# A change to a kernel

A Trainium2 kernel in raw Bass. Each change is traced through the code before it is run; then its result is given, and at the end why.

## The inputs

From the reference program:

~~~python
D_MODEL = 1024
BATCH = 1
SEQ = 512
DEPTH = 2
GRID_W = 64
CTX_LEN = 256
MIX_WIDTH = D_MODEL
F_GROUPS = 4
F_CH = MIX_WIDTH // 2 // F_GROUPS
F_WIDTH = F_GROUPS * F_CH
H_DIFF = 4
DH = MIX_WIDTH // 2 // H_DIFF // 2
DV = 2 * DH
QK_WIDTH = H_DIFF * 2 * DH
ATT_WIDTH = H_DIFF * DV
F0 = 0
Q0 = F0 + F_WIDTH
K0 = Q0 + QK_WIDTH
V0 = K0 + QK_WIDTH
G0 = V0 + ATT_WIDTH
EVEN_IN = G0 + MIX_WIDTH
CONV_WIDTH = MIX_WIDTH
CONV_K = 3
ODD_IN = 4 * CONV_WIDTH
N_EVEN = (DEPTH + 1) // 2
N_ODD = DEPTH // 2
ROPE_BASE = 10000.0
Q_BLOCK = 128
EPS = 1e-6
ATTN_SCALE = DH ** -0.5
HEAD_DIM = 64
A_HEADS = 8
A_KV = 2
B_HEADS = 8
B_KV = 2
C_HEADS = 16
D_FF = 2816
WINDOW = 128
NA_KH = 8
NA_KW = 16
ROPE_THETA = 10000.0
EVEN_IN_2 = (A_HEADS + 2 * A_KV + B_HEADS + 2 * B_KV) * HEAD_DIM
EVEN_OUT = (A_HEADS + B_HEADS) * HEAD_DIM
ODD_IN_2 = 3 * C_HEADS * HEAD_DIM
ODD_OUT = C_HEADS * HEAD_DIM
NEG_INF = -1e30
_drawn_inputs = setup_inputs
def setup_inputs(seed=0):
    out = dict(first_inputs(seed))
    for name, value in second_inputs(seed + 1).items():
        if name != "x":
            out[name + "_2"] = value
    return out
def setup_inputs(seed=0):
    import zlib
    import numpy as np
    out = dict(_drawn_inputs(seed))
    spreads = {}
    factors = {'even_q_norm': 8.0,
     'even_k_norm': 8.0,
     'even_lambda_q1': 8.0,
     'even_subln': 6.927,
     'mix_norm_2': 2.692,
     'a_q_norm_2': 8.0,
     'a_k_norm_2': 8.0,
     'b_sink_2': 64.0,
     'c_rel_bias_2': 7.107}
    for name, (base, spread) in spreads.items():
        noise = np.random.default_rng([zlib.crc32(name.encode()), seed]).standard_normal(out[name].shape)
        drawn = base * np.exp(spread * noise) if base else spread * noise
        out[name] = __import__('jax').numpy.asarray(drawn.astype(out[name].dtype))
    for name, factor in factors.items():
        out[name] = (out[name] * factor).astype(out[name].dtype)
    return out
~~~

## The kernel

This version passes the check below. Parts that the changes do not touch are left out, as marked.

~~~python
import math
from contextlib import ExitStack
import concourse.bass as bass
from concourse import mybir
import numpy as np
P = 128
F32 = mybir.dt.float32
F32R = mybir.dt.float32r
ALU = mybir.AluOpType
ACT = mybir.ActivationFunctionType
AX = mybir.AxisListType
D = 1024
TOK = 512
CTX = 256
KEYS = TOK + CTX
DH = 64
DFF = 2816
# ... lines 18 to 21 left out
KT = D // P
JT = DFF // P
GW = 8 * P
RAW = 4
# ... lines 26 to 82 left out
def in_two(ap):
    return ap.rearrange("p (a b) -> p a b", b=P)
def build(nc, wstream, vecs, lams, xt, ctxt, cmat, rope, dft, wmask, nmask, nbias, out):
    with ExitStack() as ctx:
        def sb(name, shape, dt=F32):
            return ctx.enter_context(nc.sbuf_tensor(name, shape, dt))
        def sem(name):
            return ctx.enter_context(nc.semaphore(name))
        raw = sb("raw", [P, RAW, GW])
        w_hi = sb("w_hi", [P, SPLIT, GW], F32R)
        w_lo = sb("w_lo", [P, SPLIT, GW], F32R)
        ar = sb("ar", [P, 30720], F32R)
        x = sb("x", [P, KT, TOK])
        vec = sb("vec", [P, NVEC])
        mat = sb("mat", [P, 5, P])
        rt = sb("rt", [P, 4, TOK])
        tb = sb("tb", [P, 8, TOK])
        nb = sb("nb", [P, 5, TOK])
        par = sb("par", [P, 120])
# ... lines 102 to 107 stand in the diff
        acc, sd, rstd = nb[:, 2, :], nb[:, 3, :], nb[:, 4, :]
        HALF = TOK // 2
        def area(off, a, b):
            return ar[:, off:off + a * b].rearrange("p (a b) -> p a b", a=a)
        def flat(ap):
            return ap.rearrange("p a b -> p (a b)")
# ... lines 114 to 117 left out
        FAB = [[area(22528 + 2048 * b + 1024 * s, 4, 256) for s in range(2)] for b in range(2)]
# ... lines 119 to 123 left out
        PTA = [[area(3072 * b + 1536 * s, 6, 2 * P) for s in range(2)] for b in range(2)]
        YA = [area(6144 + 4096 * s, KT, TOK) for s in range(2)]
        H = [area(4096 * s, KT, TOK) for s in range(2)]
        A_FFN = [area(8192 + JT * TOK * s, JT, TOK) for s in range(2)]
# ... lines 128 to 132 left out
        E_PT = [[area(4096 * b + 2048 * s, 4, TOK) for s in range(2)] for b in range(2)]
        Y2 = [area(22528 + 4096 * s, KT, TOK) for s in range(2)]
        O_V = ar[:, 8192:17408].rearrange("p (z k q c) -> p z k q c", z=18, k=4, q=2)
        O_Y = [[ar[:, 8192 + 1024 * hp + TOK * s:8192 + 1024 * hp + TOK * (s + 1)] for hp in range(KT)] for s in range(2)]
# ... lines 137 to 139 left out
        O_H = [area(17408 + 4096 * s, KT, TOK) for s in range(2)]
        O_P = [tb[:, :, :].rearrange("p a b -> p (a b)")[:, 3 * P * i:3 * P * (i + 1)] for i in range(10)]
        def bias_buffer(hp):
            if hp % 2:
                return nb[:, 0:2, :].rearrange("p a b -> p (a b)")[:, 0:6 * P]
# ... lines 145 to 150 left out
        SUMS_AT = (9, 13, 17, 20)
        def sum0(u):
            return tiny[:, 32 + u:33 + u]
        C_WIN = tb[:, 3, 0:KT * 38].rearrange("p (k c) -> p k c", k=KT)
# ... lines 155 to 161 stand in the diff
            return 2 if v < 14 else 3
        def pair_late(w):
            return [v for v in (w - 3, w - 2) if 0 <= v < 32 and v + late(v) == w]
# ... lines 165 to 182 left out
        VA_BANKS = (0, 1, 2, 4, 5, 3)
# ... lines 184 to 205 left out
        s_ld = {n: sem("loaded_" + n) for n in ("vec", "mat", "x", "ctx", "rope", "rope2", "dft", "dftc", "x2", "wmask", "lams",
# ... lines 207 to 234 left out
        at = {n: sem("attn_" + n) for n in ("s", "mx", "e", "r", "p0", "p", "t", "hi", "lo", "o", "ob", "osq", "oss",
                                            "oln", "ors", "y", "yhi", "ylo", "dg", "oad", "c")}
        bt = {n: sem("attn2_" + n) for n in ("s", "mx", "e", "sink", "r", "p", "t", "hi", "lo", "o", "yhi", "ylo")}
        ct = {n: sem("attn3_" + n) for n in ("s", "mx", "e", "p", "t", "hi", "lo", "o", "yhi", "y0", "ylo", "qk_hi", "bm", "r")}
# ... lines 239 to 245 stand in the diff
                        ("odd_in", 32), ("odd_out", 8), ("ffn0", 52), ("even2", 12), ("even2_out", 8),
                        ("ffn1", 52), ("ffn2", 52), ("odd2_v", 8), ("odd2_qk", 16), ("odd2_out", 8),
                        ("ffn3", 52)]:
            TILE0[name] = tiles
            tiles += n
        FFN_X = {"ffn0": "n2", "ffn1": "n4", "ffn2": "n5", "ffn3": "n7"}
        FFN_NEXT = {"ffn0": "n3", "ffn1": "n5", "ffn2": "n6", "ffn3": "n8"}
# ... lines 253 to 258 stand in the diff
                    return KT if what in ("hi", "lo") else 0
                if k == "n0" and what == "t":
                    return 0
                if what in ("ss", "ln", "rs"):
# ... lines 263 to 268 stand in the diff
        block = ctx.enter_context(nc.Block())
        def xtile(m):
            return x[:, m, :] if isinstance(m, int) else x[:, bass.ds(m, 1), :].rearrange("p o n -> p (o n)")
# ... lines 272 to 318 left out
        def _(pool):
            pool.memset(still[:, :], 0.0).then_inc(s_still, 1)
            pool.wait_ge(s_still, 1)
            def split(g, n, t=0, guard=True, pairs=False, after=None):
                j = n % RAW
                src, hi, lo = raw[:, j, :], weights(0, n, t), weights(1, n, t)
                if pairs:
                    src = axial(src)
                    hi, lo = (w.rearrange("p (h x c) -> p h x c", x=32, c=2) for w in (hi, lo))
# ... lines 328 to 335 left out
            def split_half(g, n, half, nth):
                j, cols = n % RAW, slice(half * TOK, (half + 1) * TOK)
# ... lines 338 to 351 left out
            def split_apart(half):
                cols = slice(half * TOK, (half + 1) * TOK)
# ... lines 354 to 376 left out
            def bias_mask(w):
                hp, j = divmod(w, 4)
# ... lines 379 to 472 left out
        def _(pe):
# ... lines 474 to 478 left out
            def group(bank, n, rhs, ready=None, t=0, kn=KT, k0=0, first=True, last=True,
                      middle=None):
# ... lines 481 to 491 left out
            def side_by_side(many, tile_no, n, rhs, norm, halves=False):
# ... lines 493 to 496 left out
                for k in range(KT // 2):
                    h_ready(norm, "hi")(k)
# ... lines 499 to 516 left out
                            mm = step(i, k, q)
                    mm.then_inc(s_group, 1)
            def sum_squares_late(norm, bank=7):
                pe.wait_ge(ns["acc"], norm0(norm, "acc") + KT - 1)
# ... lines 521 to 531 stand in the diff
                    pe.wait_ge(s_ld["mat"], 16)
                    sum_squares("n0")
                if p == 5:
                    gains = vec[:, VEC["q_g"]:VEC["q_g"] + 4]
# ... lines 536 to 538 left out
                for c in range(4):
                    i, kk = 2 * p + c // 2, c % 2
                    k, q = 2 * (i % 4) + kk, i // 4
                    mm = pe.matmul(pb[32 * c:32 * c + 32, 0, :], C_WIN[:, k, 6 - 2 * q:38 - 2 * q],
                                   ADA0[p % 4][:, c * TOK:(c + 1) * TOK], start=(p == 0),
# ... lines 544 to 549 stand in the diff
                    pe.wait_ge(s_raw[g % RAW], ring_count(g))
                    q = i // 4
                    for kk in range(2):
                        k, c = 2 * (i % 4) + kk, 2 * (i % 2) + kk
# ... lines 554 to 557 left out
            def fold_rows(src, bank):
                for q in range(4):
                    mm = pe.matmul(pb[:, bank, 8 * q:8 * q + 8], src[:, q * P:(q + 1) * P], fold, start=True, stop=True)
                mm.then_inc(s_turned, 1)
# ... lines 562 to 567 stand in the diff
                group(m % 4, SPL0["gate_in"] + m, lambda b, k: HA[b][:, k, 0:TOK],
                      middle=(lambda: sum_squares("n0c", 6, CTX)) if m == 3 else None)
            def by_parity(ap):
                return ap.rearrange("p (h i s) -> p s h i", h=2, s=2)
# ... lines 572 to 583 left out
            def fourier2(g):
# ... lines 585 to 587 left out
                elif g == 0:
                    pe.wait_ge(ns["rs"], norm0("n0c", "rs") + 1)
# ... lines 590 to 676 left out
            def scores_a(u):
# ... lines 678 to 681 left out
                for i, (a, b) in enumerate(PASSES):
                    for n0, n1, bank in ((0, TOK, 4), (TOK, KEYS, 5)):
                        for m in range(2):
                            rows = slice(64 * m, 64 * m + 64)
# ... lines 686 to 789 left out
            for m in range(8):
                bank_free(TILE0["odd_out"] + m)
                group(m % 4, SPL0["odd_out"] + m, lambda b, k: YO[b][:, k, :],
                      (lambda k: pe.wait_ge(ht["ylo"], k + 1)) if m == 0 else None)
            def ffn(name):
                n0, t0, norm, i = SPL0[name], TILE0[name], FFN_X[name], FFN_NUM[name]
# ... lines 796 to 802 stand in the diff
                        group(j, n0 + j, lambda b, k: H[b][:, k, :], None, t * 4)
                with pe.Fori(0, 2) as t:
                    for m in range(4):
                        bank_free(t0 + 44 + m, t * 4)
                        for c in range(3):
                            pe.wait_ge(ft["alo"], JT * i + min(8 * c + 8, JT))
                            group(m, n0 + 44 + 3 * m + c, lambda b, k: A_FFN[b][:, k, :], None, t * 12,
                                  kn=min(8, JT - 8 * c), k0=8 * c, first=(c == 0), last=(c == 2))
# ... lines 811 to 813 left out
            def even2_tile(m):
                bank_free(TILE0["even2"] + m)
                def extras():
                    if m == 1:
                        sum_squares("n3", 5)
                    if 1 <= m <= 10:
                        qk_extra(12 + m - 1)
                group(m % 4, SPL0["even2"] + m, lambda b, k: H[b][:, k, :], h_ready("n3") if m == 0 else None,
                      middle=extras)
# ... lines 823 to 833 left out
            def scores_b(w):
# ... lines 835 to 839 left out
                lo, hi = (0, 4) if g == 0 else (chunks_of(j)[0], chunks_of(j)[-1] + 1)
                for q, (a, b) in enumerate(PASSES):
                    for side in range(2):
                        rows = slice(64 * side, 64 * side + 64)
# ... lines 844 to 848 left out
            def turn_b(w):
                g, i, j = pair_b(w)
                for side in range(2):
                    n = 2 * w + side
                    pe.wait_ge(bt["p"], n + 1)
                    if n >= 3:
                        pe.wait_ge(bt["lo"], n - 2)
# ... lines 856 to 921 left out
            for half in range(2):
                pe.wait_ge(s_ev, TILE0["odd2_v"])
                if half == 1:
                    pe.wait_ge(ns["rs"], norm0("n6", "rs") + 1)
                    pe.wait_ge(s_rcol, 2)
                for i in range(4):
                    n = SPL0["odd2_v"] + 4 * half + i
                    arrived(n)
                    for kk in range(2):
                        k = 2 * i + kk
                        if half == 0:
                            pe.wait_ge(ns["lo"], norm0("n6x", "lo") + k + 1)
# ... lines 934 to 946 left out
            def scores_c(w):
                hp, j = divmod(w, 4)
                if w >= 1:
                    pe.wait_ge(ct["mx"], 2 * w)
                pe.wait_ge(s_ev, TILE0["odd2_qk"] + 2 * hp + 2)
                first, step = NEAR[j]
                qq, kk = O_QK[hp % 2]
                for i, (a, b) in enumerate(PASSES):
                    for side in range(2):
                        rows = slice(64 * side, 64 * side + 64)
                        mm = pe.matmul(in_two(pb[:, C_BANKS[side], 0:2 * P]), qq[a][rows, j * P:(j + 1) * P],
                                       blocks(kk[b][rows, :], first, step), start=(i == 0), stop=(i == 2))
                        if i == 2:
                            mm.then_inc(ct["s"], 1)
            def turn_c(w):
# ... lines 962 to 983 stand in the diff
                mm.then_inc(ct["o"], 1)
            def qk_piece(n):
                m, piece = divmod(n, 4)
                if piece == 0:
                    pe.wait_ge(s_ev, TILE0["odd2_qk"] + (m - 1 if m > 1 else -4))
                    arrived(SPL0["odd2_qk"] + m)
                    if m == 0:
                        pe.wait_ge(ns["lo"], norm0("n6", "lo") + KT)
# ... lines 992 to 997 left out
            def out_c(m, k):
                n = SPL0["odd2_out"] + m
                if k == 0:
                    if m < 2:
                        pe.wait_ge(s_ev, TILE0["odd2_qk"] + 15 + m)
                    else:
                        pe.wait_ge(ct["mx"], 64)
                    arrived(n)
                pe.wait_ge(ct["ylo"], 4 * k + 4)
# ... lines 1007 to 1037 left out
        def _(act):
            act.dma_start(vec[:, :], vecs).then_inc(s_ld["vec"], 16)
            act.dma_start(x[:, :, :], xt).then_inc(s_ld["x"], 16)
            act.dma_start(mat[:, :, :], cmat).then_inc(s_ld["mat"], 16)
# ... lines 1042 to 1130 left out
            def qk_rotate(c, bank):
                out = rotated(c)
                for i in range(4):
                    to, of = 32 * i, 32 * (i ^ 1)
# ... lines 1135 to 1185 left out
            for u in range(23):
# ... lines 1187 to 1189 left out
                if u >= 8 and u % 4 == 0 and u < 21:
                    h = (u - 8) // 4
                    act.wait_ge(at["o"], 2 * h + 2)
                    act.activation(nb[:, 1, :], pb[:, 1, :], ACT.Square).then_inc(at["osq"], 1)
                if u - 1 in SUMS_AT:
                    h = SUMS_AT.index(u - 1)
                    act.wait_ge(at["oss"], h + 1)
                    act.activation(nb[:, 2, :], pb[:, 2, :], ACT.Ln, scale=1.0 / P).then_inc(at["oln"], 1)
                    act.wait_ge(at["oln"], h + 1)
                    act.activation(nb[:, 3, :], nb[:, 2, :], ACT.Exp, scale=-0.5).then_inc(at["ors"], 1)
                if u - 2 in SUMS_AT:
                    h = SUMS_AT.index(u - 2)
                    act.wait_ge(at["y"], h + 1)
                    act.activation(YA[0][:, 4 + h, :], nb[:, 4, :], ACT.Copy).then_inc(at["yhi"], 1)
# ... lines 1204 to 1225 left out
                if 1 <= u < 5:
                    act.activation(YA[0][:, u - 1, :], x[:, u - 1, :], ACT.Copy).then_inc(at["yhi"], 1)
            act.wait_ge(at["ylo"], 8)
# ... lines 1229 to 1231 left out
            def next_norm(norm, m, evacuated):
                act.wait_ge(s_ev, evacuated)
                if norm == "n6":
                    gain = vcol("mix_g", 8 + m)
                    act.activation(inner(H[0][:, m, :]), inner_columns(x[:, m, :]), ACT.Copy, scale=gain)
                    act.activation(edges(H[0][:, m, :]), edge_columns(x[:, m, :]), ACT.Copy, scale=gain)\
                        .then_inc(ns["hi"], 1)
                if norm in LATER:
# ... lines 1240 to 1242 left out
                    act.activation(tile(H[0], m), xtile(m), ACT.Copy, scale=scale).then_inc(ns["hi"], 1)
            def tail(norm, tile0):
                for m in range(8):
                    next_norm(norm, m, tile0 + m + 1)
                    norm_square(norm, m, x[:, m, :])
# ... lines 1248 to 1253 stand in the diff
                    act.wait_ge(ns["t"], norm0(norm, "t") + k + 1)
                    dst, src = H[0][:, k, :], pb[:, 5 + k % 2, :] if norm == "n1" else tb[:, k % 2, :]
                    if permute:
                        dst, src = col_order(O_H[0][:, k, :]), by_column(src)
                    if permute and k == 6:
                        v_rows_hi(0)
                    if shift is None:
                        act.activation(dst, src, ACT.Copy).then_inc(ns["hi"], 1)
                    else:
                        act.activation(dst, src, ACT.Identity, bias=par[:, shift + k:shift + k + 1])\
                            .then_inc(ns["hi"], 1)
            tail("n1", TILE0["even_out"])
            hi_tiles("n1", 56)
            with act.Fori(0, 8) as t:
# ... lines 1268 to 1270 left out
                act.activation(tile(YO[0], t), tb[:, 6, :], ACT.Copy).then_inc(ht["yhi"], 1)
            act.preload_act_table_set(LN_EXP)
            tail("n2", TILE0["odd_out"])
            def ffn(name):
                t0, i, nxt = TILE0[name], FFN_NUM[name], FFN_NEXT[name]
                with act.Fori(0, JT // 2) as t:
                    for j in range(2):
                        act.wait_ge(s_ev, t * 4 + (t0 + 2 * j + 1))
                        act.activation(tb[:, 2 + j, :], tb[:, j, :], ACT.Silu).then_inc(ft["s"], 1)
                        act.wait_ge(ft["a"], t * 2 + (JT * i + j + 1))
# ... lines 1281 to 1306 left out
            def v_hi(i):
                act.wait_ge(s_vt, i + 1)
                act.wait_ge(s_zero, 2 * (i + 1))
                for side in range(2):
                    cols = slice(64 * side, 64 * side + 64)
# ... lines 1312 to 1314 left out
            for w in range(32 + 6):
# ... lines 1316 to 1320 left out
                for v in pair_late(w):
# ... lines 1322 to 1325 left out
                    for side in range(2):
                        n = 2 * v + side
                        act.wait_ge(bt["t"], n + 1)
                        act.activation(E_PT[side][0][:, c0:c0 + cs, j * P:(j + 1) * P],
                                       pb[:, T_BANKS[n % 3], 0:cs * P].rearrange("p (a b) -> p a b", a=cs),
                                       ACT.Copy).then_inc(bt["hi"], 1)
# ... lines 1332 to 1367 left out
            def load_bias(hp):
                act.dma_start(bias_buffer(hp).rearrange("p (h c) -> p h c", h=2),
                              nbias[2 * hp:2 * hp + 2].rearrange("h p c -> p h c")).then_inc(s_nb[hp % 2], 16)
            def qk_hi(m):
                i, w = divmod(m, 2)
                if i >= 2:
                    act.wait_ge(ct["s"], 8 * (i - 1))
                act.wait_ge(s_group, SPL0["odd2_qk"] + m + 1)
                act.activation(O_QK[i % 2][w][0], pb[:, m % 2, :], ACT.Copy, scale=-SCALE if w == 0 else 1.0)\
                    .then_inc(ct["qk_hi"], 1)
# ... lines 1378 to 1381 left out
            for w in range(32 + 5):
                if w % 2 == 1 and (w + 3) // 2 < 16:
                    qk_hi((w + 3) // 2)
                if w >= 6 and w % 2 == 0:
                    half = (w - 6) // 2
                    hp, which = divmod(half, 2)
                    act.wait_ge(ct["o"], 2 * half + 2)
# ... lines 1389 to 1395 stand in the diff
                    for side in range(2):
                        p, col = O_P[2 * (v % 5) + side][:, 0:2 * P], 40 + 2 * (v % 4) + side
                        act.activation(p, p, ACT.Copy, scale=tiny[:, col:col + 1]).then_inc(ct["p"], 1)
                if 2 <= w < 34:
                    v = w - 2
                    j = v % 4
# ... lines 1402 to 1411 stand in the diff
                    for side in range(2):
                        act.wait_ge(ct["mx"], 2 * w + side + 1)
                        p, col = O_P[2 * (w % 5) + side][:, 0:2 * P], 2 * (w % 4) + side
                        act.activation(p, p, ACT.Exp, scale=-1.0, bias=tiny[:, 8 + col:9 + col],
                                       accum_out=tiny[:, 16 + col:17 + col]).then_inc(ct["e"], 1)
                    if j == 3 and hp + 2 < 8:
                        load_bias(hp + 2)
            tail("n7", TILE0["odd2_out"])
            ffn("ffn3")
            for k in range(KT):
                act.wait_ge(ns["t"], norm0("n8", "t") + k + 1)
# ... lines 1423 to 1425 left out
        def _(dve):
# ... lines 1427 to 1431 left out
            def norm_add(norm, k, n=TOK):
                dve.wait_ge(ns["sq"], norm0(norm, "sq") + k + 1)
                if k == 0:
                    dve.tensor_copy(acc[:, 0:n], sq[0][:, 0:n]).then_inc(ns["acc"], 1)
                else:
                    dve.wait_ge(ns["acc"], norm0(norm, "acc") + k)
                    dve.tensor_tensor(acc[:, 0:n], acc[:, 0:n], sq[k % 2][:, 0:n], ALU.add)\
                        .then_inc(ns["acc"], 1)
# ... lines 1440 to 1443 left out
            dve.tensor_scalar(tiny[:, 48:56], vec[:, VEC["sink"]:VEC["sink"] + 8], -1.0, None, ALU.mult).then_inc(s_sinks, 1)
            dve.wait_ge(s_sinks, 1)
            dve.wait_ge(s_ld["x"], 16)
# ... lines 1447 to 1452 stand in the diff
            for k in range(KT):
                dve.tensor_tensor(x[:, k, :], x[:, k, :], rstd, ALU.mult).then_inc(s_xr, 1)
            dve.wait_ge(s_turned, 1)
# ... lines 1456 to 1459 left out
            def modulation(which):
                link(dve.tensor_tensor(by_chunk(par[:, 32 + 8 * which:40 + 8 * which]), both[:, which, 0:2],
                                       by_chunk(vec[:, ada_b:ada_b + 8]), ALU.add))
                link(dve.tensor_tensor(by_chunk(pb[:, 5, 64:72]), both[:, which, 2:4],
                                       by_chunk(vec[:, ada_b + 8:ada_b + 16]), ALU.add))
                dve.scalar_tensor_tensor(par[:, 16 + 8 * which:24 + 8 * which], pb[:, 5, 64:72], 1.0,
                                         vec[:, norm_g:norm_g + 8], ALU.add, ALU.mult).then_inc(s_par, 1)
                dve.wait_ge(s_par, which + 1)
            modulation(0)
            def norm_now(norm, k, src, rs, scale, t_buf):
                if k >= 2:
                    dve.wait_ge(ns["lo"], norm0(norm, "lo") + k - 1)
                dve.scalar_tensor_tensor(t_buf, src, scale, rs, ALU.mult, ALU.mult).then_inc(ns["t"], 1)
            def norm_lo(norm, k, dst_lo, dst_hi, t_buf, shift=None):
                dve.wait_ge(ns["hi"], norm0(norm, "hi") + k + 1)
                if shift is None:
                    dve.wait_ge(ns["t"], norm0(norm, "t") + k + 1)
                    dve.tensor_tensor(dst_lo, t_buf, dst_hi, ALU.subtract).then_inc(ns["lo"], 1)
                else:
                    dve.wait_ge(ns["t"], norm0(norm, "t") + k + 1)
                    dve.scalar_tensor_tensor(dst_lo, t_buf, shift, dst_hi, ALU.add, ALU.subtract)\
                        .then_inc(ns["lo"], 1)
            dve.wait_ge(s_xr, KT)
            def n0_even(k):
                if k >= 2:
                    dve.wait_ge(ns["lo"], k - 1)
                dve.tensor_scalar(pb[:, 2, :], x[:, k, :], par[:, 16 + k:17 + k], par[:, 32 + k:33 + k],
                                  ALU.mult, ALU.add).then_inc(s_even, 1)
            def n0_lo(k):
                dve.wait_ge(s_odd if k % 2 else s_even, k // 2 + 1)
                dve.wait_ge(ns["hi"], k + 1)
                dve.tensor_tensor(HA[1][:, k, 0:TOK], pb[:, 2 + k % 2, :], HA[0][:, k, 0:TOK].bitcast(F32),
                                  ALU.subtract).then_inc(ns["lo"], 1)
# ... lines 1493 to 1504 left out
            dve.wait_ge(ns["ss"], norm0("n0", "ss") + 1)
            for k in range(KT):
                norm_add("n0c", k, CTX)
            dve.wait_ge(ns["rs"], norm0("n0c", "rs") + 1)
# ... lines 1509 to 1524 left out
            for m in range(6):
# ... lines 1526 to 1531 left out
                if 1 <= m < 5:
                    g = m - 1
                    for half in range(2):
                        dve.wait_ge(s_fab_hi, 2 * g + half + 1)
                        dst = [FAB[g % 2][s][:, 2 * half:2 * half + 2, :].rearrange("p a b -> p (a b)")
# ... lines 1537 to 1613 left out
            def v_part_lo(n):
                t = V_ORDER[n]
                bank = VA_BANKS[t]
# ... lines 1617 to 1629 left out
            def turned_lo(v, half):
                cols = slice((v % 2) * P, (v % 2) * P + P)
                dst = [PTA[v // 2 % 2][part][:, 3 * half:3 * half + 3, cols] for part in range(2)]
# ... lines 1633 to 1637 left out
            for u in range(23):
# ... lines 1639 to 1686 left out
                if 2 <= u < 6:
                    dve.wait_ge(at["yhi"], u - 1)
                    dve.tensor_tensor(YA[1][:, u - 2, :], x[:, u - 2, :], YA[0][:, u - 2, :].bitcast(F32),
                                      ALU.subtract).then_inc(at["ylo"], 1)
# ... lines 1691 to 1699 left out
            def update(norm, m, bank, scale, permute=False):
# ... lines 1701 to 1703 left out
                dve.scalar_tensor_tensor(xm, src, scale, xm, ALU.mult, ALU.add).then_inc(s_ev, 1)
            def tail(norm, seg, groups_per_tile, group0, tile0, scale, permute=False, bank0=0, banks=None):
# ... lines 1706 to 1710 left out
                for m in range(8):
                    if norm != "n7" or m == 0:
                        next_update(m)
                    if norm == "n7" and m < KT - 1:
                        next_update(m + 1)
                    if norm == "n6":
                        dve.wait_ge(ns["hi"], norm0("n6x", "hi") + m + 1)
                        dve.wait_ge(s_ev, tile0 + m + 1)
                        hi, gain = H[0][:, m, :].bitcast(F32), vcol("mix_g", 8 + m)
                        dve.scalar_tensor_tensor(inner(H[1][:, m, :]), inner_columns(x[:, m, :]), gain, inner(hi),
                                                 ALU.mult, ALU.subtract)
                        for side in range(2):
                            ins = dve.scalar_tensor_tensor(edges(H[1][:, m, :])[:, side], edge_columns(x[:, m, :])[:, side],
                                                           gain, edges(hi)[:, side], ALU.mult, ALU.subtract)
                        ins.then_inc(ns["lo"], 1)
                    if norm in LATER:
                        gain, i = LATER[norm]
                        dve.wait_ge(ns["hi"], norm0(norm, "hi") + m + 1)
                        dve.wait_ge(s_ev, tile0 + m + 1)
                        dve.scalar_tensor_tensor(H[1][:, m, :], x[:, m, :], vcol(gain, i + m),
                                                 H[0][:, m, :].bitcast(F32), ALU.mult, ALU.subtract)\
                            .then_inc(ns["lo"], 1)
                    if norm == "n7" and m == KT - 2:
                        continue
                    if norm == "n7" and m == KT - 1:
# ... lines 1736 to 1741 stand in the diff
                    dve.tensor_copy(edges(accp), edge_columns(acc)).then_inc(s_accp, 1)
            def norm_tiles(norm, scale, shift=None, permute=False):
                dve.wait_ge(ns["rs"], norm0(norm, "rs") + 1)
                root, t_buf = (pb[:, 4, :], pb[:, 5:7, :]) if norm == "n1" else (rstd, tb[:, 0:2, :])
                for k in range(KT + 1):
                    if k < KT:
                        norm_now(norm, k, x[:, k, :], root, scale(k), t_buf[:, k % 2, :])
                    if k >= 1:
                        q = k - 1
                        lo, hi, t_in = H[1][:, q, :], H[0][:, q, :].bitcast(F32), t_buf[:, q % 2, :]
                        if permute:
                            lo, hi, t_in = col_order(O_H[1][:, q, :]), col_order(O_H[0][:, q, :].bitcast(F32)), \
# ... lines 1754 to 1756 left out
                        norm_lo(norm, q, lo, hi, t_in, None if shift is None else shift(q))
# ... lines 1758 to 1764 left out
            with dve.Fori(0, 8) as t:
# ... lines 1766 to 1787 left out
                dve.wait_ge(ht["yhi"], t + 1)
                dve.tensor_tensor(tile(YO[1], t), tb[:, 6, :], tile(YO[0], t).bitcast(F32), ALU.subtract)\
                    .then_inc(ht["ylo"], 1)
            chain[0] += 8 * LINKS
            tail("n2", "odd_out", 1, SPL0["odd_out"], TILE0["odd_out"], lambda m: par[:, 72 + m:73 + m])
            def ffn(name):
                n0, t0, i = SPL0[name], TILE0[name], FFN_NUM[name]
                dve.wait_ge(ns["rs"], norm0(FFN_X[name], "rs") + 1)
# ... lines 1796 to 1834 left out
            def v_lo(i):
                dve.wait_ge(s_vhi, 6 + 2 * i + 2)
                for side in range(2):
                    cols = slice(64 * side, 64 * side + 64)
# ... lines 1839 to 1847 left out
            for w in range(32 + 6):
# ... lines 1849 to 1879 left out
                for s in half_side(w - 1):
                    if s % 4 == 3:
                        head = s // 4
                        dve.wait_ge(bt["yhi"], head + 1)
                        dve.tensor_tensor(Y2[1][:, head, :], pb[:, 2, :], Y2[0][:, head, :].bitcast(F32),
                                          ALU.subtract).then_inc(bt["ylo"], 1)
                for v in pair_late(w):
                    j = v % 4
                    c0, cs = (0, 4) if v < 16 else (chunks_of(j)[0], len(chunks_of(j)))
                    for side in range(2):
                        n = 2 * v + side
                        dst = [E_PT[side][part][:, c0:c0 + cs, j * P:(j + 1) * P] for part in range(2)]
                        dve.wait_ge(bt["hi"], n + 1)
                        dve.tensor_tensor(dst[1], pb[:, T_BANKS[n % 3], 0:cs * P].rearrange("p (a b) -> p a b", a=cs),
                                          dst[0].bitcast(F32), ALU.subtract).then_inc(bt["lo"], 1)
# ... lines 1895 to 1897 left out
            def v_rows_lo(half):
                for t in range(4):
                    dve.wait_ge(s_vhi, 10 + 4 * half + t + 1)
                    dst = [O_V[:, 8 * half + 2:8 * half + 10, t, s, :] for s in range(2)]
                    dve.scalar_tensor_tensor(dst[1], pb[:, 4 * half + t, :].rearrange("p (z c) -> p z c", z=8),
                                             rcol[:, t:t + 1], dst[0].bitcast(F32), ALU.mult, ALU.subtract)\
# ... lines 1904 to 1906 left out
            def qk_lo(m):
                i, w = divmod(m, 2)
                dve.wait_ge(ct["qk_hi"], m + 1)
                dve.scalar_tensor_tensor(O_QK[i % 2][w][1], pb[:, m % 2, :], -SCALE if w == 0 else 1.0,
                                         O_QK[i % 2][w][0].bitcast(F32), ALU.mult, ALU.subtract)\
# ... lines 1912 to 1914 left out
            for w in range(32 + 5):
                if w % 2 == 1 and (w + 3) // 2 < 16:
                    qk_lo((w + 3) // 2)
                if w >= 6 and w % 2 == 0:
                    half = (w - 6) // 2
                    hp, which = divmod(half, 2)
                    dve.wait_ge(ct["yhi"], 2 * half + 2)
# ... lines 1922 to 1933 stand in the diff
                    n = 2 * P
                    dve.wait_ge(ct["s"], 2 * w + 2)
                    dve.wait_ge(ct["bm"], 2 * w + 2)
                    for side in range(2):
                        p = O_P[2 * (w % 5) + side][:, 0:n]
                        dve.tensor_tensor_reduce(p, pb[:, C_BANKS[side], 0:n], p, 1.0, 3.0e38, ALU.add, ALU.min,
                                                 tiny[:, 8 + c + side:9 + c + side]).then_inc(ct["mx"], 1)
                if 2 <= w < 34:
                    v = w - 2
# ... lines 1943 to 1951 stand in the diff
                    dve.wait_ge(ct["e"], 2 * w + 2)
                    dve.reciprocal(tiny[:, 40 + c:42 + c], tiny[:, 16 + c:18 + c]).then_inc(ct["r"], 1)
            tail("n7", "odd2_out", 1, SPL0["odd2_out"], TILE0["odd2_out"], lambda m: 1.0, permute=True,
                 banks=OUT_BANKS)
            ffn("ffn3")
            dve.wait_ge(ns["rs"], norm0("n8", "rs") + 1)
# ... lines 1958 to 1960 left out
def constants():
    f = np.float32
    ident, ones = np.eye(P, dtype=f), np.ones((P, P), f)
    head = np.kron(np.eye(2, dtype=f), np.ones((DH, DH), f))
# ... lines 1965 to 1970 left out
    cmat = np.stack([ident, ones, head, by_pairs, by_partners], 1)
    pos = np.arange(TOK)
    half = DH // 2
# ... lines 1974 to 1982 left out
    norm = 1.0 / math.sqrt(TOK * P)
# ... lines 1984 to 1999 left out
def kernel(**inputs):
# ... lines 2001 to 2042 left out
    def cols(v):
# ... lines 2044 to 2046 left out
    def rows(v):
# ... lines 2048 to 2077 left out
~~~

## The check

Each version is built for the chip and then run in the instruction-level simulator with its race detector on. The run must end, and the outputs must be finite and agree with the reference within bounds. A version can fail by a data race, a semaphore race, a deadlock, NaN or inf, wrong values, a read of memory that it has not written, or a refusal by the build. The simulator fills memory that was never written with NaN and refuses most reads of bytes that still belong to an earlier tile.

## Change 1, to the kernel above

~~~diff
--- before.py
+++ after.py
@@ -102,6 +102,7 @@
         tiny = sb("tiny", [P, 72])
         still = sb("still", [P, 4])
         c_win = sb("c_win", [P, KT, 40])
+        ones_r = sb("ones_r", [P, P], F32R)
         pb = ctx.enter_context(nc.psum_tensor("pb", [P, 8, 512], F32))
         ident, ones, bones, by_pairs, by_partners = (mat[:, i, :] for i in range(5))
         sq = [nb[:, 0, :], nb[:, 1, :]]
@@ -155,7 +156,9 @@
         S_BANKS = ((0, 1), (4, 5))
         T_BANKS = (3, 6, 7)
         C_BANKS = (4, 5)
-        CT_BANKS = (2, 3, 6)
+        def turn_place(w, side):
+            return pb[:, 2 + w % 2, 2 * P * side:2 * P * side + 2 * P]
+        VALUE_BANKS = (7, 6)
         P_ROWS = ((5, 3), (0, 1), (2, 4), (6, 7))
         SINK = 3 * P
         def late(v):
@@ -239,7 +242,8 @@
         ht = {n: sem("conv_" + n) for n in ("s", "yhi", "ylo")}
         ft = {n: sem("ffn_" + n) for n in ("s", "a", "ahi", "alo")}
         NORMS = ["n0", "n0c", "n1", "n2", "n3", "n4", "n5", "n6x", "n6", "n7", "n8"]
-        ns = {n: sem(f"norm_{n}") for n in ("sq", "acc", "ss", "ln", "rs", "t", "hi", "lo")}
+        ns = {n: sem(f"norm_{n}") for n in ("sq", "acc", "ss", "ln", "rs", "t", "hi", "lo", "ah", "al")}
+        s_ones = sem("ones_rounded")
         s_out = sem("stored")
         TILE0, tiles = {}, 0
         for name, n in [("gate_in", 8), ("fourier", 4), ("k", 4), ("q", 4), ("v", 4), ("even_out", 8),
@@ -253,6 +257,8 @@
         FFN_NUM = {"ffn0": 0, "ffn1": 1, "ffn2": 2, "ffn3": 3}
         LATER = {"n2": ("ffn1_g", 0), "n3": ("mix_g", 0), "n4": ("ffn2_g", 0), "n5": ("ffn1_g", 8), "n6x": ("mix_g", 8), "n7": ("ffn2_g", 8)}
         LAST_SQUARE = ("n1", "n8")
+        TWO_PASS = ("n2", "n4", "n5", "n7")
+        acc_parts = [A_FFN[s][:, JT - 1, :] for s in range(2)]
         def norm0(norm, what):
             def of(k):
                 if k == "n6x":
@@ -263,6 +269,8 @@
                     return 1
                 if what == "acc" and k in LAST_SQUARE:
                     return KT - 1
+                if what in ("ah", "al"):
+                    return 1 if k in TWO_PASS else 0
                 return 0 if (what == "t" and k in LATER) else KT
             return sum(of(k) for k in NORMS[:NORMS.index(norm)])
         accp, rcol = nb[:, 0, :], tiny[:, 52:56]
@@ -521,11 +529,19 @@
                 pe.matmul(pb[:, bank, :], ones, acc, start=True, stop=False)
                 pe.wait_ge(ns["sq"], norm0(norm, "sq") + KT)
                 pe.matmul(pb[:, bank, :], ones, sq[(KT - 1) % 2], start=False, stop=True).then_inc(ns["ss"], 1)
+            def sum_squares_twice(norm, bank=7):
+                pe.wait_ge(ns["ah"], norm0(norm, "ah") + 1)
+                pe.wait_ge(s_ones, 1)
+                pe.matmul(pb[:, bank, :], ones_r[:, :], acc_parts[0], start=True, stop=False)
+                pe.wait_ge(ns["al"], norm0(norm, "al") + 1)
+                pe.matmul(pb[:, bank, :], ones_r[:, :], acc_parts[1], start=False, stop=True).then_inc(ns["ss"], 1)
             def sum_squares(norm, bank=7, n=TOK):
                 pe.wait_ge(ns["acc"], norm0(norm, "acc") + KT)
                 pe.matmul(pb[:, bank, 0:n], ones, acc[:, 0:n], start=True, stop=True).then_inc(ns["ss"], 1)
             def h_ready(norm, part="lo"):
                 return lambda k: pe.wait_ge(ns[part], norm0(norm, part) + k + 1)
+            def between(n):
+                pe.matmul(pb[:, 6, 0:n], ones, flat(mat[:, 0:4, :])[:, 0:n], start=True, stop=True)
             pe.wait_ge(s_csil, 1)
             for p in range(COUNT["ada0"] // 2):
                 if p == 3:
@@ -544,6 +560,10 @@
                                    stop=(p == COUNT["ada0"] // 2 - 1))
                     if kk == 1:
                         mm.then_inc(s_ada, 1)
+                if p in (5, 6):
+                    between(TOK)
+                if p == 7:
+                    between(TOK // 2)
             def ada_pair(u):
                 for i in (2 * u, 2 * u + 1):
                     g = RAW0["ada1"] + i
@@ -562,6 +582,7 @@
             pe.wait_ge(s_row, 1)
             pe.wait_ge(s_fold, 1)
             fold_rows(tb[:, 2, :], 4)
+            between(TOK)
             side_by_side(2, TILE0["gate_in"], SPL0["gate_in"], lambda b, k: HA[b][:, k, 0:TOK], "n0", halves=True)
             for m in range(2, 8):
                 bank_free(TILE0["gate_in"] + m)
@@ -796,7 +817,7 @@
                 for j in range(4):
                     bank_free(t0 + j)
                     group(j, n0 + j, lambda b, k: H[b][:, k, :], h_ready(norm) if j == 0 else None,
-                          middle=(lambda: sum_squares(norm)) if j == 1 else None)
+                          middle=(lambda: sum_squares_twice(norm)) if j == 2 else None)
                 with pe.Fori(1, JT // 2) as t:
                     for j in range(4):
                         bank_free(t0 + j, t * 4)
@@ -962,22 +983,22 @@
                 for side in range(2):
                     n = 2 * w + side
                     pe.wait_ge(ct["p"], n + 1)
-                    if n >= 3:
-                        pe.wait_ge(ct["lo"], n - 2)
+                    if side == 0 and w >= 2:
+                        pe.wait_ge(ct["lo"], 2 * (w - 2) + 2)
                     for c in range(2):
                         to = 1 - c if w % 4 == 0 else c
-                        mm = pe.transpose(pb[:, CT_BANKS[n % 3], to * P:(to + 1) * P],
+                        mm = pe.transpose(turn_place(w, side)[:, to * P:(to + 1) * P],
                                           O_P[2 * (w % 5) + side][:, c * P:(c + 1) * P], ident)
                     mm.then_inc(ct["t"], 1)
             def values_c(half, side):
                 hp, which = divmod(half, 2)
                 pe.wait_ge(ct["lo"], 4 * half + 2 + side + 1)
-                if side == 0 and half >= 1:
-                    pe.wait_ge(ct["ylo"], 2 * half)
+                if side == 0 and half >= 2:
+                    pe.wait_ge(ct["ylo"], 2 * (half - 1))
                 for c, (k, q0, q1) in enumerate(NEAR_VALUES[which]):
                     o0 = 2 * P * side + (q0 - 2 * which) * P
                     for b in range(2):
-                        mm = pe.matmul(pb[:, 7, o0:o0 + (q1 - q0) * P],
+                        mm = pe.matmul(pb[:, VALUE_BANKS[half % 2], o0:o0 + (q1 - q0) * P],
                                        O_V[:, 2 * hp + 2 + side, k, :, :].rearrange("p q c -> p (q c)"),
                                        O_PT[side][b][:, k, q0 * P:q1 * P], start=(c == 0 and b == 0),
                                        stop=(c == 2 and b == 1))
@@ -1248,6 +1269,9 @@
                 if norm == "n1":
                     norm_rstd(norm, 3, dst=pb[:, 4, :])
                 elif norm != "n3":
+                    if norm in TWO_PASS:
+                        act.wait_ge(ns["acc"], norm0(norm, "acc") + KT)
+                        act.activation(acc_parts[0], acc, ACT.Copy).then_inc(ns["ah"], 1)
                     norm_rstd(norm)
             def hi_tiles(norm, shift=None, permute=False):
                 for k in range(KT):
@@ -1389,7 +1413,7 @@
                     for side in range(2):
                         rows = slice(64 * side, 64 * side + 64)
                         act.activation(O_Y[0][hp][rows, 2 * P * which:2 * P * (which + 1)],
-                                       pb[0:64, 7, 2 * P * side:2 * P * (side + 1)], ACT.Copy).then_inc(ct["yhi"], 1)
+                                       pb[0:64, VALUE_BANKS[half % 2], 2 * P * side:2 * P * (side + 1)], ACT.Copy).then_inc(ct["yhi"], 1)
                 if 1 <= w < 33:
                     v = w - 1
                     act.wait_ge(ct["r"], v + 1)
@@ -1402,10 +1426,9 @@
                     if v % 2 == 0 and v >= 4:
                         act.wait_ge(ct["o"], 2 * (v // 2 - 1))
                     for side in range(2):
-                        n = 2 * v + side
-                        act.wait_ge(ct["t"], n + 1)
+                        act.wait_ge(ct["t"], 2 * v + 2)
                         act.activation(O_PT[side][0][:, NEAR_CHUNKS[j], j * P:(j + 1) * P],
-                                       in_two(pb[:, CT_BANKS[n % 3], 0:2 * P]),
+                                       in_two(turn_place(v, side)),
                                        ACT.Copy).then_inc(ct["hi"], 1)
                 if w < 32:
                     hp, j = divmod(w, 4)
@@ -1447,6 +1470,7 @@
             for k in range(KT):
                 norm_add("n0", k)
             dve.wait_ge(s_ld["mat"], 16)
+            dve.tensor_copy(ones_r[:, :], ones).then_inc(s_ones, 1)
             dve.tensor_reduce(fold, ident.rearrange("p (c q) -> p q c", c=4)[:, 0:8, :], AX.X, ALU.add)\
                 .then_inc(s_fold, 1)
             dve.wait_ge(ns["rs"], 1)
@@ -1736,6 +1760,9 @@
                         norm_add(norm, KT - 2)
                     if m < KT - 1 or norm not in LAST_SQUARE:
                         norm_add(norm, m)
+                if norm in TWO_PASS:
+                    dve.wait_ge(ns["ah"], norm0(norm, "ah") + 1)
+                    dve.tensor_tensor(acc_parts[1], acc, acc_parts[0].bitcast(F32), ALU.subtract).then_inc(ns["al"], 1)
                 if norm == "n6":
                     dve.wait_ge(ns["acc"], norm0("n6", "acc") + KT)
                     dve.tensor_copy(inner(accp), inner_columns(acc))
@@ -1922,12 +1949,12 @@
                     cols = slice(2 * P * which, 2 * P * (which + 1))
                     for side in range(2):
                         rows = slice(64 * side, 64 * side + 64)
-                        dve.tensor_tensor(nb[rows, 2, 0:2 * P], pb[0:64, 7, 2 * P * side:2 * P * (side + 1)],
+                        dve.tensor_tensor(nb[rows, 2, 0:2 * P], pb[0:64, VALUE_BANKS[half % 2], 2 * P * side:2 * P * (side + 1)],
                                           O_Y[0][hp][rows, cols].bitcast(F32), ALU.subtract).then_inc(ct["y0"], 1)
                     for side in range(2):
                         rows = slice(64 * side, 64 * side + 64)
                         dve.wait_ge(ct["y0"], 2 * half + side + 1)
-                        dve.tensor_tensor(O_Y[1][hp][rows, cols], pb[64:128, 7, 2 * P * side:2 * P * (side + 1)],
+                        dve.tensor_tensor(O_Y[1][hp][rows, cols], pb[64:128, VALUE_BANKS[half % 2], 2 * P * side:2 * P * (side + 1)],
                                           nb[rows, 2, 0:2 * P], ALU.add).then_inc(ct["ylo"], 1)
                 if w < 32:
                     j, c = w % 4, 2 * (w % 4)
@@ -1943,9 +1970,8 @@
                     j = v % 4
                     for side in range(2):
                         dst = [O_PT[side][part][:, NEAR_CHUNKS[j], j * P:(j + 1) * P] for part in range(2)]
-                        n = 2 * v + side
-                        dve.wait_ge(ct["hi"], n + 1)
-                        dve.tensor_tensor(dst[1], in_two(pb[:, CT_BANKS[n % 3], 0:2 * P]),
+                        dve.wait_ge(ct["hi"], 2 * v + 2)
+                        dve.tensor_tensor(dst[1], in_two(turn_place(v, side)),
                                           dst[0].bitcast(F32), ALU.subtract).then_inc(ct["lo"], 1)
                 if w < 32:
                     c = 2 * (w % 4)
~~~

### Trace

1. Hunks in order.
 - `ones_r`: new SBUF tensor, [128,128] F32R, 512 bytes per partition.
 - `CT_BANKS` (2,3,6) goes; `turn_place(w, side)` gives bank 2+w%2, columns 256*side to +256. `VALUE_BANKS=(7,6)` is new.
 - `ns` gains "ah" and "al"; `s_ones` is new. `TWO_PASS`, `acc_parts` (last slot of each A_FFN part) and two lines of `norm0` are new.
 - PE: `sum_squares_twice` and `between` (bank 6) are new, with calls at p=5,6,7 and after `fold_rows`. `ffn` takes its norm sum in group j=2 instead of j=1.
 - PE: `turn_c` and `values_c` change places and waits.
 - ACT: an `acc` copy in `tail`; the bank in yhi; the wait and place in hi.
 - DVE: the `ones_r` copy, the `acc_parts[1]` subtract, the bank in y0/ylo, the wait and place in lo.

2. Space. The printed tensors other than `vec`, `w_hi` and `w_lo` add to 16384+122880+16384+2560+8192+16384+10240+480+288+16+1280 = 195088 bytes. Each SPLIT step costs 8192. SPLIT and NVEC are on left-out lines. With SPLIT=2 the sum is 211472, then `vec`, then 512 new bytes, against about 212,800 usable. The new version fits if NVEC is at most about 200. The total cannot be formed, so this remains a small open risk.

3. `turn_c` banks. w=0 writes bank 2, columns 0..255 and 256..511; w=1 bank 3; w=2 bank 2 again; w=31 bank 3. Could PE write side 1 while ACT reads side 0 of the same bank? ACT now has `act.wait_ge(ct["t"], 2 * v + 2)`, which needs both sides transposed. Could DVE read side 0 while ACT reads side 1? The Trainium skill's PSUM page says two engines in one bank × quadrant collide even on disjoint columns. DVE has `dve.wait_ge(ct["hi"], 2 * v + 2)`, so both ACT copies are done. Closed on both.

4. Reuse of the turn bank. At w=2, `pe.wait_ge(ct["lo"], 2 * (w - 2) + 2)` asks for 2, so both subtracts of w=0 are complete; at w=16 it asks for 30, and at w=31 for 60. DVE's lo follows ACT's hi, so both readers are covered. Side 1 writes without a further wait, into the same bank that has just been freed. The old side-0 wait was `ct["lo"]` at n-2 = 2w-2, the same number, so no longer chain appears. ACT waiting for both sides cannot cycle: t of side 1 needs only `ct["p"]` 2w+2, which ACT issues one iteration earlier.

5. `values_c`. Half 0 uses bank 7, half 1 bank 6, half 2 bank 7. The wait at half 2 is `ct["ylo"]` 2, at half 15 it is 28. Two increments per half make 2*(half-1) the completion of halves 0 to half-2, the last user of that bank. Does this also cover the ACT reader? DVE waits `ct["yhi"]` 2*half+2 before y0, and ylo comes after y0. ACT waits `ct["o"]` 2*half+2, so it does not read while PE still writes that bank. For halves 0 and 1 there is no wait; bank 6 and 7 were last read by the odd2_v evacuation. The first values wait on `ct["lo"]` comes from DVE after `v_rows_lo`, and lo follows ACT's hi. Ordered.

6. All readers use `VALUE_BANKS[half % 2]`: yhi, y0 and ylo, with rows 0:64 and 64:128 as before. nb[rows,2] is still only DVE's.

7. Does `out_c` use bank 6 while half 15 (now in bank 6) is still being read? `OUT_BANKS` is on a left-out line. The printed waits are `s_ev` for m<2, which fits the qk banks 0 and 1, and `ct["mx"]` 64 for the others, which is what frees score banks 4 and 5. Nothing printed puts it on bank 6; this stays open but unsupported.

8. `acc_parts`: ar columns 18944..19455 and 30208..30719. What is live there when ACT writes part 0? ACT waits `ns["acc"]` norm0+KT; acc needs all eight squares, hence all eight updated tiles, hence all output groups complete on PE. So Y2[1] (26624..30719, for n4) and the previous A_FFN (n5) have had their PE reads. DVE writes part 1 after `ah`, still later.

9. Who overwrites the parts before PE reads them? The next writes of slot 21 are in the same ffn at t=10. DVE's `ffn` first waits `ns["rs"]`, which needs `ss`, raised by the second matmul; ACT's writes come after its own `norm_rstd`. Closed.

10. Counts of "ah": norm0 gives n2 0, n4 1, n5 2, n7 3; waits 1 to 4. The new `if` precedes the final return, and n6x returns 0 earlier. FFN_X names exactly n2, n4, n5, n7. Is the ACT increment reached for n5? The passing `elif norm != "n3"` shows that `tail` serves norms from FFN_NEXT, so n5 comes through it.

11. Deadlock in ffn? PE reaches group j=2 using banks 0, 1 and 2, whose `bank_free` concerns earlier tiles; DVE's al needs only ah, and ah only acc. ACT's `norm_rstd` then waits for ss. No cycle.

12. Values. `ones_r` is DVE-written after the `mat` load, with `s_ones` awaited on PE. The part matmuls have both operands F32R; hi plus lo restores acc, with start True then False in bank 7. The next rewrite of `acc` is by a later DVE instruction, behind ah.

13. `between`: lhsT `ones`, moving operand 512 columns of `mat`, F32, one bank. `mat` was awaited at p=3. Does someone read bank 6 meanwhile? The printed accesses of that time are banks 0, 2, 3, 4, 5 and 7; the next printed user is n0c's sum with start True, on the same engine, where matmuls complete in order. The bank of the gains matmul at p=5 is left out; no printed line puts it in bank 6.

14. Forecast: no printed fault. The riskiest new access is the shared turn bank with two sides in it, closed by the `2 * v + 2` waits on t and hi. What remains is left-out bank lists and the space total; a bank race would be the likeliest failure.

Verdict before the run: it passes the check (chance of passing: 79 in 100).

### Result

The version failed with a data race.

~~~text
RaceCondition: Single-core race (core 0)
WRITE(nb) without proper synchronization with prior op READ(nb) which is DVE instruction #1338, but this WRITE is only synchronized with DVE instructions through #1337.
Prior Instruction I-14061 : DVE TensorTensor wait:S[attn3_y0]>=27 out=[dt.float32r@ar_set+15104:[[30720, 64], [1, 256]]] in=[dt.float32@pb_set+265216:[[4096, 64], [1, 256]], dt.float32@nb_set+1024:[[2560, 64], [1, 256]]] op=AluOpType.add  update:S[attn3_ylo]++1
Current Instruction I-14073 : DVE TensorTensor wait:S[attn3_yhi]>=30 out=[dt.float32@nb_set+1024:[[2560, 64], [1, 256]]] in=[dt.float32@pb_set+3584:[[4096, 64], [1, 256]], dt.float32@ar_set+15360:[[30720, 64], [1, 256]]] op=AluOpType.subtract  update:S[attn3_y0]++1
~~~

## Trying a fix

The message names two DVE instructions. I-14061, with y0>=27 and output 15104 = 8192+6*1024+512+256, is the side-0 ylo add of half 13, reading nb slot 2 (offset 1024). I-14073, with yhi>=30 and pb offset 3584 (bank 7), is the side-0 y0 subtract of half 14, overwriting that slot. Formerly `values_c` waited for ylo 2*half, so o, then yhi, ordered the write. The change made it 2*(half-1), 26 here, while half 13 ends at 28. Its lo waits, 59 and 60, finish at w=31, before that add at w=32. Half 15 has the same gap: its lo ends at w=33, half 14's add runs at w=34. A repair can order each y0 write after the previous half's ylo reads; a DVE wait does so and keeps both value banks.

~~~diff
--- before.py
+++ after.py
@@ -1947,4 +1947,6 @@
                     hp, which = divmod(half, 2)
                     dve.wait_ge(ct["yhi"], 2 * half + 2)
+                    if half >= 1:
+                        dve.wait_ge(ct["ylo"], 2 * half)
                     cols = slice(2 * P * which, 2 * P * (which + 1))
                     for side in range(2):
~~~

Each half adds two to ylo, so 2*half covers both sides of every earlier half: 28 before half 14, 30 before half 15. Those increments precede the wait on DVE, so it cannot deadlock, and later ones are ordered after it. No space is added. The run stopped before the output tiles and the n7 sum; a second fault there, likely over the left-out `OUT_BANKS`, is the main risk, but printed waits give it little support. Chance of passing: 89 in 100.

The patched version passed the check.

The run confirms that ordering each y0 write after the previous half's adds is enough; it was not made on a chip. The patch cures the fault and keeps both value banks. It adds order only for halves 14 and 15. That the failing run "stopped before the output tiles" guesses at left-out lines: `out_c` for m<2 waits on neither of the last halves at its first k.

## Why change 1 failed

The checker's rule, from the message, demands synchronisation even between two instructions of DVE. Through half 13 another chain supplied it: at w=30 DVE issues `ct["mx"]` after half 12's adds, ACT waits on it, and DVE waits for `ct["e"]`. From w=32 `if w < 32` ends that chain.

On a chip the queue is strict FIFO and other DVE operations lie between. The Trainium skill's VectorE page says one intervening operation removed its read-after-write staleness; it measured no write-after-read. Harm looks unlikely; not run.

The trace in hindsight. Step 6 drew too much from a remark that is true of the printed loop: "nb[rows,2] is still only DVE's." One owning engine was taken as order, though the kernel itself makes DVE wait for its own subtracts with `dve.wait_ge(ct["y0"], 2 * half + side + 1)`. Step 5 examined the weakened ylo wait only for the two PSUM banks and did not ask what else the old `2 * half` had protected.

The printed y0 and add lines keep columns `0:2 * P` for every half, while only the banks alternate. Working the last halves by hand would have shown the gap. Step 14 named the turn bank as the riskiest access, where the waits do close. Its "no printed fault" was false, and its likeliest failure, a bank race, was not the one reported: the race is on the SBUF scratch in `nb`. The patched version leaves the turn bank and the value banks as the change made them, and it passed.

To carry over. When a change loosens a wait because a buffer was doubled, list every buffer that the old wait ordered transitively, the scratch of the engine that raises the semaphore included, and work through the last trips, where other chains of waits may have ended.
